# A change to a kernel

A Trainium2 kernel in Tile. Each change is traced through the code before it is run; then its result is given, and at the end why.

## The inputs

From the reference program:

~~~python
D_MODEL = 2048
BATCH = 1
SEQ = 256
DEPTH = 2
HEAD_DIM = 128
MIX_WIDTH = D_MODEL
N_HEADS_A = MIX_WIDTH // (2 * HEAD_DIM)
N_HEADS_B = MIX_WIDTH // (2 * HEAD_DIM)
N_HEADS_C = MIX_WIDTH // HEAD_DIM
N_KV_C = N_HEADS_C // 4
GRID_W = 64
NA_ROW_WIN = 8
NA_COL_WIN = 16
DILATED_BRANCHES = ((128, 1), (512, 4), (2048, 16))
C_RADIUS = 128
BAND_BLOCK = 128
D_FF = 4 * D_MODEL
NORM_EPS = 1e-6
NEG_INF = -1e30
kernel_name = "hybrid_natten_dilated_swa_encoder"
_drawn_inputs = setup_inputs
def setup_inputs(seed: int = 0) -> dict:
    key = jax.random.key(seed)
    ks = jax.random.split(key, 13)
    n_even = (DEPTH + 1) // 2
    n_odd = DEPTH // 2
    d = D_MODEL
    w_even_in = 3 * (N_HEADS_A + N_HEADS_B) * HEAD_DIM
    w_odd_in = (N_HEADS_C + 2 * N_KV_C) * HEAD_DIM
    f32 = jnp.float32
    return {
        'x': jax.random.normal(ks[0], (BATCH, SEQ, d), f32),
        'attn_norm': 1.0 + 0.02 * jax.random.normal(ks[1], (DEPTH, d), f32),
        'mlp_norm': 1.0 + 0.02 * jax.random.normal(ks[2], (DEPTH, d), f32),
        'w_mlp_in': jax.random.normal(ks[3], (DEPTH, d, D_FF), f32) * d ** -0.5,
        'w_mlp_out': jax.random.normal(ks[4], (DEPTH, D_FF, d), f32) * D_FF ** -0.5,
        'even_w_in': jax.random.normal(ks[5], (n_even, d, w_even_in), f32) * d ** -0.5,
        'even_rpb': 0.5 * jax.random.normal(ks[6], (n_even, N_HEADS_A, 2 * NA_ROW_WIN - 1, 2 * NA_COL_WIN - 1), f32),
        'even_w_out': jax.random.normal(ks[7], (n_even, MIX_WIDTH, d), f32) * MIX_WIDTH ** -0.5,
        'odd_w_qkv': jax.random.normal(ks[8], (n_odd, d, w_odd_in), f32) * d ** -0.5,
        'odd_sink': jax.random.normal(ks[9], (n_odd, N_HEADS_C), f32),
        'odd_w_out': jax.random.normal(ks[10], (n_odd, MIX_WIDTH, d), f32) * MIX_WIDTH ** -0.5,
        'final_norm': 1.0 + 0.02 * jax.random.normal(ks[11], (d,), f32),
    }
def setup_inputs(seed=0):
    import zlib
    import numpy as np
    out = dict(_drawn_inputs(seed))
    spreads = {}
    factors = {'attn_norm': 5.169, 'odd_sink': 2.797, 'final_norm': 2.896}
    for name, (base, spread) in spreads.items():
        noise = np.random.default_rng([zlib.crc32(name.encode()), seed]).standard_normal(out[name].shape)
        drawn = base * np.exp(spread * noise) if base else spread * noise
        out[name] = __import__('jax').numpy.asarray(drawn.astype(out[name].dtype))
    for name, factor in factors.items():
        out[name] = (out[name] * factor).astype(out[name].dtype)
    return out
~~~

## The kernel

This version passes the check below.

~~~python
from contextlib import ExitStack
import concourse.bass as bass
import concourse.tile as tile
from concourse import mybir
from concourse.masks import make_identity
from concourse._compat import with_exitstack
F32 = mybir.dt.float32
F32R = mybir.dt.float32r
AF = mybir.ActivationFunctionType
ALU = mybir.AluOpType
AX = mybir.AxisListType
PSUM = bass.MemoryType.PSUM
P = 128
T = 256
D = 2048
KT = D // P
FF = 8192
NH = 16
NKV = 4
GRID = 64
NEG = -1e30
EPS = 1e-6
SCALE = 128.0 ** -0.5
TW = 384
def slopes(n):
    return [2.0 ** (-8.0 * (i + 1) / n) for i in range(n)]
@with_exitstack
def encoder(ctx: ExitStack, tc: tile.TileContext, a: dict, outT: bass.AP):
    nc = tc.nc
    const = ctx.enter_context(tc.tile_pool(name="const", bufs=1))
    raw = ctx.enter_context(tc.tile_pool(name="raw", bufs=3))
    whi = ctx.enter_context(tc.tile_pool(name="whi", bufs=5))
    wlo = ctx.enter_context(tc.tile_pool(name="wlo", bufs=5))
    work = ctx.enter_context(tc.tile_pool(name="work", bufs=3))
    norm = ctx.enter_context(tc.tile_pool(name="norm", bufs=1))
    acc_ps = ctx.enter_context(tc.tile_pool(name="acc_ps", bufs=3, space=PSUM))
    aux_ps = ctx.enter_context(tc.tile_pool(name="aux_ps", bufs=1, space=PSUM))
    xs = const.tile([P, KT, T], F32, name="xs")
    g = const.tile([P, 5, KT], F32, name="g")
    nc.scalar.dma_start(g, a["gains"])
    for i in range(4):
        nc.scalar.dma_start(xs[:, 4 * i:4 * i + 4, :], a["xT"][:, 4 * i:4 * i + 4, :])
    u = const.tile([P, KT, 2, T], F32R, name="u")
    tabs = const.tile([P, 3, TW], F32, name="tabs")
    nc.gpsimd.dma_start(tabs, a["tabs"])
    mask_a = const.tile([P, GRID], F32, name="mask_a")
    nc.gpsimd.dma_start(mask_a, a["mask_a"])
    sink = const.tile([P, NH], F32, name="sink")
    nc.gpsimd.dma_start(sink, a["sink"].partition_broadcast(P))
    ident = const.tile([P, P], F32, name="ident")
    make_identity(nc, ident)
    ones = const.tile([P, P], F32, name="ones")
    nc.vector.memset(ones, 1.0)
    ssq = const.tile([P, T], F32, name="ssq")
    rb = const.tile([P, T], F32, name="rb")
    rb2 = const.tile([P, T], F32, name="rb2")
    def load_unit(src, pieces=2):
        r = raw.tile([P, KT, P], F32, name="r")
        parts = []
        n = KT // pieces
        for i in range(pieces):
            s = slice(i * n, (i + 1) * n)
            if pieces > 2 or i == 0:
                d = s if pieces > 2 else slice(0, KT)
                nc.sync.dma_start(r[:, d, :], src[:, d, :])
            h = whi.tile([P, KT // 2, P], F32R, name="h")
            l = wlo.tile([P, KT // 2, P], F32R, name="l")
            nc.scalar.activation(h[:, :n, :], r[:, s, :], AF.Copy)
            nc.vector.tensor_sub(l[:, :n, :], r[:, s, :], h[:, :n, :].bitcast(F32))
            parts.append((h, l))
        return parts, n
    def unit_matmuls(ps, src, act, first=True, last=True, pieces=2):
        parts, n = load_unit(src, pieces)
        for k in range(KT):
            h, l = parts[k // n]
            nc.tensor.matmul(ps, h[:, k % n, :], act[:, k].rearrange("p a t -> p (a t)"),
                             start=first and k == 0, stop=False)
            nc.tensor.matmul(ps[:, :T], l[:, k % n, :], act[:, k, 0, :],
                             start=False, stop=last and k == KT - 1)
    def joined(ps):
        t = work.tile([P, T], F32, name="t")
        nc.scalar.activation(t, ps[:, T:], AF.Copy)
        z = work.tile([P, T], F32, name="z")
        nc.vector.tensor_add(z, ps[:, :T], t)
        return z
    def split(hi, lo, src):
        nc.scalar.activation(hi, src, AF.Copy)
        nc.vector.tensor_sub(lo, src, hi.bitcast(F32))
    def prepare(k, which, first=False):
        x = xs[:, k, :]
        if which < 4:
            nc.scalar.activation(u[:, k, 0, :], x, AF.Copy, scale=g[:, which, k:k + 1])
            nc.vector.scalar_tensor_tensor(u[:, k, 1, :], x, g[:, which, k:k + 1],
                                           u[:, k, 0, :].bitcast(F32), op0=ALU.mult, op1=ALU.subtract)
        if k == 0:
            nc.scalar.activation(ssq, x, AF.Square)
        else:
            sq = work.tile([P, T], F32, name="sq")
            nc.scalar.activation(sq, x, AF.Square)
            nc.vector.tensor_add(ssq, ssq, sq)
    def finish_norm(squared):
        ps = aux_ps.tile([P, 512], F32, name="m_ps", bufs=2)
        nc.tensor.matmul(ps[:, :T], ones, ssq, start=True, stop=True)
        v = norm.tile([P, T], F32, name="v")
        nc.vector.tensor_scalar(v, ps[:, :T], 1.0 / D, EPS, op0=ALU.mult, op1=ALU.add)
        r0 = norm.tile([P, T], F32, name="r0")
        nc.scalar.activation(r0, v, AF.Ln)
        nc.scalar.activation(r0, r0, AF.Exp, scale=-0.5)
        e = norm.tile([P, T], F32, name="e")
        nc.vector.scalar_tensor_tensor(e, r0, -0.5, r0, op0=ALU.mult, op1=ALU.mult)
        nc.vector.tensor_mul(e, e, v)
        nc.vector.scalar_tensor_tensor(rb, e, 1.5, r0, op0=ALU.add, op1=ALU.mult)
        if squared:
            nc.vector.tensor_mul(rb2, rb, rb)
    def projected(src, scale, pool, name, bufs, pieces=1):
        ps = acc_ps.tile([P, 2 * T], F32, name="acc")
        unit_matmuls(ps, src, u, pieces=pieces)
        z = joined(ps)
        nc.vector.scalar_tensor_tensor(z, z, scale, rb, op0=ALU.mult, op1=ALU.mult)
        return z
    def to_parts(z, pool, name, bufs):
        w = pool.tile([P, 2, T], F32R, name=name, bufs=bufs)
        split(w[:, 0, :], w[:, 1, :], z)
        return w
    def to_rows(z, pool, name, bufs):
        ps = aux_ps.tile([P, 512], F32, name="m_ps", bufs=2)
        for j in range(2):
            nc.tensor.transpose(ps[:, j * P:(j + 1) * P], z[:, j * P:(j + 1) * P], ident)
        w = pool.tile([P, 2, T], F32R, name=name, bufs=bufs)
        split(w[:, 0, :], w[:, 1, :], ps[:, :T])
        return w
    def attend(pool, o, head, q, k, v, biases, sink_col=None):
        s_ps = aux_ps.tile([P, 2, T], F32, name="s_ps", bufs=2)
        for i in range(2):
            qs = slice(i * P, (i + 1) * P)
            for n, (x, y) in enumerate(((0, 0), (0, 1), (1, 0))):
                nc.tensor.matmul(s_ps[:, i, :], q[:, x, qs], k[:, y, :], start=n == 0, stop=n == 2)
        s = pool.tile([P, 2, T], F32, name="s", bufs=2)
        st = pool.tile([P, 8], F32, name="st", bufs=4)
        for i in range(2):
            nc.vector.tensor_tensor_reduce(s[:, i, :], s_ps[:, i, :], biases[i], -1.0, 3e38,
                                           ALU.add, ALU.min, st[:, i:i + 1])
        nm, den = st[:, 0:2], st[:, 2:4]
        if sink_col is not None:
            nc.vector.tensor_scalar(nm, nm, sink_neg[:, head:head + 1], None, op0=ALU.min)
            nc.vector.tensor_scalar(st[:, 4:6], nm, sink_col, None, op0=ALU.add)
            nc.scalar.activation(st[:, 6:8], st[:, 4:6], AF.Exp)
        e = s
        for i in range(2):
            nc.scalar.activation(e[:, i, :], s[:, i, :], AF.Exp, bias=st[:, i:i + 1], scale=-1.0,
                                 accum_out=st[:, 2 + i:3 + i])
        if sink_col is not None:
            nc.vector.tensor_add(den, den, st[:, 6:8])
        rd = pool.tile([P, 2], F32, name="rd", bufs=4)
        nc.vector.reciprocal(rd, den)
        pn = e
        for i in range(2):
            nc.vector.tensor_scalar(pn[:, i, :], e[:, i, :], rd[:, i:i + 1], None, op0=ALU.mult)
        p_ps = aux_ps.tile([P, 2, T], F32, name="p_ps", bufs=1)
        for j in range(2):
            for i in range(2):
                nc.tensor.transpose(p_ps[:, j, i * P:(i + 1) * P], pn[:, i, j * P:(j + 1) * P], ident)
        pt = pool.tile([P, 2, 2, T], F32R, name="pt", bufs=2)
        split(pt[:, 0], pt[:, 1], p_ps)
        o_ps = aux_ps.tile([P, 512], F32, name="m_ps", bufs=2)
        n = 0
        for j in range(2):
            js = slice(j * P, (j + 1) * P)
            for x, y in ((0, 0), (0, 1), (1, 0)):
                nc.tensor.matmul(o_ps[:, :T], v[:, x, js], pt[:, y, j, :], start=n == 0, stop=n == 5)
                n += 1
        split(o[:, head, 0, :], o[:, head, 1, :], o_ps[:, :T])
    def add_to_residual(ps, c, scale=None):
        z = joined(ps)
        if scale is not None:
            nc.vector.tensor_mul(z, z, scale)
        nc.vector.tensor_add(xs[:, c, :], xs[:, c, :], z)
    def project_out(w, o, which):
        for c in range(KT):
            ps = acc_ps.tile([P, 2 * T], F32, name="acc")
            unit_matmuls(ps, w[c], o)
            add_to_residual(ps, c)
            prepare(c, which)
    def toeplitz(pool, slope, which):
        t = pool.tile([P, TW], F32, name="toep", bufs=2)
        nc.vector.scalar_tensor_tensor(t, tabs[:, 0, :], -slope, tabs[:, which, :], op0=ALU.mult, op1=ALU.add)
        return [t[:, P - P * i:P - P * i + T] for i in range(2)]
    def mlp(layer, which_next):
        with tc.tile_pool(name=f"mlp{layer}", bufs=1) as pool:
            for b in range(2):
                hid = pool.tile([P, 2 * KT, 2, T], F32R, name="hid")
                for j in range(2 * KT):
                    ps = acc_ps.tile([P, 2 * T], F32, name="acc")
                    unit_matmuls(ps, a["w_mlp_in"][layer, b * 2 * KT + j], u)
                    z = joined(ps)
                    nc.vector.scalar_tensor_tensor(z, z, 0.0, z, op0=ALU.max, op1=ALU.mult)
                    split(hid[:, j, 0, :], hid[:, j, 1, :], z)
                    if b == 0 and j == 0:
                        finish_norm(True)
                for c in range(KT):
                    ps = acc_ps.tile([P, 2 * T], F32, name="acc")
                    for half in range(2):
                        unit_matmuls(ps, a["w_mlp_out"][layer, b, c, half], hid[:, half * KT:(half + 1) * KT],
                                     first=half == 0, last=half == 1)
                    add_to_residual(ps, c, rb2)
                    if b == 1:
                        prepare(c, which_next)
    for k in range(KT):
        prepare(k, 0)
    with tc.tile_pool(name="attn0", bufs=1) as pool:
        o = pool.tile([P, NH, 2, T], F32R, name="o")
        rel = pool.tile([P, 8, 6, GRID], F32, name="rel")
        for h in range(8):
            rev = pool.tile([P, 6, GRID], F32, name="rev", bufs=2)
            for r in range(2):
                src = bass.AP(tensor=a["rpb"].tensor, offset=a["rpb"].offset + h * 465 + (5 - r) * 31 - 48,
                              ap=[[1, GRID], [31, 6], [1, GRID]])
                nc.gpsimd.dma_start(rev[r * GRID:(r + 1) * GRID], src)
            nc.gpsimd.tensor_tensor(rel[:, h], rev[:, :, ::-1],
                                    mask_a[:, None, :].to_broadcast([P, 6, GRID]), op=ALU.add)
        w = a["even_w_in"]
        sl = slopes(8)
        for h in range(NH):
            base = h if h < 8 else 24 + h - 8
            z = []
            for i, sc in enumerate((SCALE, 1.0, 1.0)):
                ps = acc_ps.tile([P, 2 * T], F32, name="acc")
                unit_matmuls(ps, w[base + 8 * i], u, pieces=4 if h == 0 and i < 2 else 2)
                if h == 0 and i == 0:
                    finish_norm(False)
                zz = joined(ps)
                nc.vector.scalar_tensor_tensor(zz, zz, sc, rb, op0=ALU.mult, op1=ALU.mult)
                if i == 0:
                    q = to_parts(zz, pool, "q", 2)
                elif i == 1:
                    k = to_parts(zz, pool, "k", 2)
                else:
                    v = to_rows(zz, pool, "v", 2)
            if h < 8:
                biases = [rel[:, h, 2 - 2 * i:6 - 2 * i, :].rearrange("p j c -> p (j c)") for i in range(2)]
            else:
                biases = toeplitz(pool, sl[h - 8], 1)
            attend(pool, o, h, q, k, v, biases)
        project_out(a["even_w_out"], o, 1)
    mlp(0, 2)
    with tc.tile_pool(name="attn1", bufs=1) as pool:
        o = pool.tile([P, NH, 2, T], F32R, name="o")
        sink_neg = pool.tile([P, NH], F32, name="sink_neg")
        nc.vector.tensor_scalar(sink_neg, sink, -1.0, None, op0=ALU.mult)
        w = a["odd_w_qkv"]
        sl = slopes(16)
        def head_rows(col, sc):
            ps = acc_ps.tile([P, 2 * T], F32, name="acc")
            unit_matmuls(ps, w[col], u)
            if col == NH:
                finish_norm(False)
            zz = joined(ps)
            nc.vector.scalar_tensor_tensor(zz, zz, sc, rb, op0=ALU.mult, op1=ALU.mult)
            return zz
        for kv in range(NKV):
            k = to_parts(head_rows(NH + kv, 1.0), pool, "k", 2)
            v = to_rows(head_rows(NH + NKV + kv, 1.0), pool, "v", 2)
            for h in range(4 * kv, 4 * kv + 4):
                q = to_parts(head_rows(h, SCALE), pool, "q", 2)
                attend(pool, o, h, q, k, v, toeplitz(pool, sl[h], 2), sink[:, h:h + 1])
        project_out(a["odd_w_out"], o, 3)
    mlp(1, 4)
    finish_norm(False)
    with tc.tile_pool(name="fin", bufs=1) as pool:
        y = pool.tile([P, KT, T], F32, name="y")
        for k in range(KT):
            nc.vector.scalar_tensor_tensor(y[:, k, :], xs[:, k, :], g[:, 4, k:k + 1], rb,
                                           op0=ALU.mult, op1=ALU.mult)
            if k % 4 == 3:
                nc.sync.dma_start(outT[:, k - 3:k + 1, :], y[:, k - 3:k + 1, :])
def _tables(np):
    d = np.abs(np.arange(P)[:, None] - np.arange(TW)[None, :] + P)
    count = (d <= 64).astype(np.int64) + (d % 4 == 0) + (d % 16 == 0)
    tabs = np.zeros((P, 3, TW), np.float32)
    tabs[:, 0] = d
    tabs[:, 1] = np.where(count > 0, np.log(np.maximum(count, 1)), NEG)
    tabs[:, 2] = np.where(d <= 128, 0.0, NEG)
    c = np.arange(P) % GRID
    start = np.clip(c - 8, 0, GRID - 16)
    col = np.arange(GRID)[None, :]
    inside = (col >= start[:, None]) & (col < start[:, None] + 16)
    return tabs, np.where(inside, 0.0, NEG).astype(np.float32)
def _units(np, w):
    k, n = w.shape
    return np.ascontiguousarray(w.reshape(k // P, P, n // P, P).transpose(2, 1, 0, 3))
def kernel(**inputs):
    import numpy as np
    import concourse.bacc as bacc
    from concourse.bass_utils import run_bass_kernel_spmd
    x = {k: np.asarray(v) for k, v in inputs.items()}
    tabs, mask_a = _tables(np)
    gains = np.concatenate([np.stack([x["attn_norm"][i], x["mlp_norm"][i]]) for i in range(2)]
                           + [x["final_norm"][None]])
    host = {
        "xT": x["x"][0].T.reshape(KT, P, T).transpose(1, 0, 2),
        "gains": gains.reshape(5, KT, P).transpose(2, 0, 1),
        "tabs": tabs,
        "mask_a": mask_a,
        "rpb": x["even_rpb"][0][:, :, ::-1],
        "sink": x["odd_sink"][0],
        "even_w_in": _units(np, x["even_w_in"][0]),
        "even_w_out": _units(np, x["even_w_out"][0]),
        "odd_w_qkv": _units(np, x["odd_w_qkv"][0]),
        "odd_w_out": _units(np, x["odd_w_out"][0]),
        "w_mlp_in": np.stack([_units(np, x["w_mlp_in"][i]) for i in range(2)]),
        "w_mlp_out": np.ascontiguousarray(
            x["w_mlp_out"].reshape(2, 2, 2, KT, P, KT, P).transpose(0, 1, 5, 2, 4, 3, 6)),
    }
    nc = bacc.Bacc("TRN2", target_bir_lowering=False, num_devices=1)
    arrays, args = {}, {}
    for name, v in host.items():
        v = np.ascontiguousarray(v)
        arrays[f"in_{name}"] = v
        args[name] = nc.dram_tensor(f"in_{name}", v.shape, mybir.dt.from_np(v.dtype), kind="ExternalInput").ap()
    outT = nc.dram_tensor("outT", (P, KT, T), F32, kind="ExternalOutput").ap()
    with tile.TileContext(nc) as tc:
        encoder(tc, args, outT)
    r = run_bass_kernel_spmd(nc, [arrays], core_ids=[0])
    got = r.results[0]["outT"]
    return np.ascontiguousarray(got.transpose(1, 0, 2).reshape(1, D, T).transpose(0, 2, 1))
~~~

## The check

Each version is built for the chip and then run in the instruction-level simulator with its race detector on. The run must end, and the outputs must be finite and agree with the reference within bounds. A version can fail by a data race, a semaphore race, a deadlock, NaN or inf, wrong values, a read of memory that it has not written, or a refusal by the build. The simulator fills memory that was never written with NaN and refuses most reads of bytes that still belong to an earlier tile. Tile gives a tile its slot at its first write; tiles of one tag take their slots in the order in which the code first writes them, while other ready work may be reordered; a deadlock over slots is found when the kernel is built.

## Change 1, to the kernel above

~~~diff
--- before.py
+++ after.py
@@ -2,7 +2,6 @@
 import concourse.bass as bass
 import concourse.tile as tile
 from concourse import mybir
-from concourse.masks import make_identity
 from concourse._compat import with_exitstack
 F32 = mybir.dt.float32
 F32R = mybir.dt.float32r
@@ -28,251 +27,426 @@
 def encoder(ctx: ExitStack, tc: tile.TileContext, a: dict, outT: bass.AP):
     nc = tc.nc
     const = ctx.enter_context(tc.tile_pool(name="const", bufs=1))
-    raw = ctx.enter_context(tc.tile_pool(name="raw", bufs=3))
+    raw = ctx.enter_context(tc.tile_pool(name="raw", bufs=4))
     whi = ctx.enter_context(tc.tile_pool(name="whi", bufs=5))
     wlo = ctx.enter_context(tc.tile_pool(name="wlo", bufs=5))
     work = ctx.enter_context(tc.tile_pool(name="work", bufs=3))
-    norm = ctx.enter_context(tc.tile_pool(name="norm", bufs=1))
     acc_ps = ctx.enter_context(tc.tile_pool(name="acc_ps", bufs=3, space=PSUM))
     aux_ps = ctx.enter_context(tc.tile_pool(name="aux_ps", bufs=1, space=PSUM))
     xs = const.tile([P, KT, T], F32, name="xs")
+    u = const.tile([P, KT, 2, T], F32R, name="u")
     g = const.tile([P, 5, KT], F32, name="g")
-    nc.scalar.dma_start(g, a["gains"])
-    for i in range(4):
-        nc.scalar.dma_start(xs[:, 4 * i:4 * i + 4, :], a["xT"][:, 4 * i:4 * i + 4, :])
-    u = const.tile([P, KT, 2, T], F32R, name="u")
     tabs = const.tile([P, 3, TW], F32, name="tabs")
-    nc.gpsimd.dma_start(tabs, a["tabs"])
     mask_a = const.tile([P, GRID], F32, name="mask_a")
-    nc.gpsimd.dma_start(mask_a, a["mask_a"])
     sink = const.tile([P, NH], F32, name="sink")
-    nc.gpsimd.dma_start(sink, a["sink"].partition_broadcast(P))
+    sink_neg = const.tile([P, NH], F32, name="sink_neg")
     ident = const.tile([P, P], F32, name="ident")
-    make_identity(nc, ident)
     ones = const.tile([P, P], F32, name="ones")
-    nc.vector.memset(ones, 1.0)
+    eps = const.tile([P, 1], F32, name="eps")
     ssq = const.tile([P, T], F32, name="ssq")
     rb = const.tile([P, T], F32, name="rb")
     rb2 = const.tile([P, T], F32, name="rb2")
-    def load_unit(src, pieces=2):
-        r = raw.tile([P, KT, P], F32, name="r")
+    rcol = const.tile([P, 2], F32, name="rcol")
+    warmed = const.tile([P, 1], F32, name="warmed")
+    nc.scalar.dma_start(g, a["gains"])
+    nc.vector.memset(eps, EPS)
+    nc.vector.memset(ones, 1.0)
+    def warm(func):
+        nc.scalar.activation(warmed, eps, func)
+    warm(AF.Sqrt)
+    AHEAD = 1
+    HALF = KT // 2
+    pending_src = []
+    loaded = []
+    def load_piece(r, src, lo, n):
+        h = whi.tile([P, HALF, P], F32R, name="h")
+        l = wlo.tile([P, HALF, P], F32R, name="l")
+        nc.scalar.activation(h[:, :n, :], r[:, lo:lo + n, :], AF.Copy)
+        nc.vector.tensor_sub(l[:, :n, :], r[:, lo:lo + n, :], h[:, :n, :].bitcast(F32))
+        return h, l
+    def take_unit():
+        while pending_src and len(loaded) <= AHEAD:
+            src = pending_src.pop(0)
+            r = raw.tile([P, KT, P], F32, name="r")
+            nc.sync.dma_start(r, src)
+            loaded.append([load_piece(r, src, i * HALF, HALF) for i in range(2)])
+        return loaded.pop(0)
+    now = [0]
+    tasks = []
+    def later(steps, fn):
+        tasks.append((now[0] + steps, len(tasks), fn))
+        tasks.sort(key=lambda t: t[0])
+    def run_due():
+        while tasks and tasks[0][0] <= now[0]:
+            tasks.pop(0)[2]()
+    def tick():
+        now[0] += 1
+        run_due()
+    def finish_tasks():
+        while tasks:
+            now[0] = max(now[0], tasks[0][0])
+            run_due()
+    def k_range(ps, parts, act, ks, first=True, last=True, summed=False):
+        for k in ks:
+            h, l = parts[k // HALF]
+            start, stop = first and k == 0, last and k == KT - 1
+            if summed:
+                nc.tensor.matmul(ps[:, :T], h[:, k % HALF, :], act[:, k, 0, :], start=start, stop=False)
+                nc.tensor.matmul(ps[:, :T], h[:, k % HALF, :], act[:, k, 1, :], start=False, stop=False)
+            else:
+                nc.tensor.matmul(ps, h[:, k % HALF, :], act[:, k].rearrange("p a t -> p (a t)"),
+                                 start=start, stop=False)
+            nc.tensor.matmul(ps[:, :T], l[:, k % HALF, :], act[:, k, 0, :], start=False, stop=stop)
+            if k % 4 == 3:
+                tick()
+    def unit(done, act, srcs=1, summed=False):
+        ps = acc_ps.tile([P, 2 * T], F32, name="acc")
+        for i in range(srcs):
+            k_range(ps, take_unit(), act[:, i * KT:(i + 1) * KT], range(KT), i == 0, i == srcs - 1, summed)
+        done(ps)
+    def some_units(done, act):
+        ps = [acc_ps.tile([P, 2 * T], F32, name="acc") for _ in done]
         parts = []
-        n = KT // pieces
-        for i in range(pieces):
-            s = slice(i * n, (i + 1) * n)
-            if pieces > 2 or i == 0:
-                d = s if pieces > 2 else slice(0, KT)
-                nc.sync.dma_start(r[:, d, :], src[:, d, :])
-            h = whi.tile([P, KT // 2, P], F32R, name="h")
-            l = wlo.tile([P, KT // 2, P], F32R, name="l")
-            nc.scalar.activation(h[:, :n, :], r[:, s, :], AF.Copy)
-            nc.vector.tensor_sub(l[:, :n, :], r[:, s, :], h[:, :n, :].bitcast(F32))
-            parts.append((h, l))
-        return parts, n
-    def unit_matmuls(ps, src, act, first=True, last=True, pieces=2):
-        parts, n = load_unit(src, pieces)
-        for k in range(KT):
-            h, l = parts[k // n]
-            nc.tensor.matmul(ps, h[:, k % n, :], act[:, k].rearrange("p a t -> p (a t)"),
-                             start=first and k == 0, stop=False)
-            nc.tensor.matmul(ps[:, :T], l[:, k % n, :], act[:, k, 0, :],
-                             start=False, stop=last and k == KT - 1)
+        for i in range(len(done)):
+            parts.append(take_unit())
+            k_range(ps[i], parts[i], act, range(KT - 2))
+        for i in range(len(done)):
+            k_range(ps[i], parts[i], act, range(KT - 2, KT))
+            done[i](ps[i])
     def joined(ps):
-        t = work.tile([P, T], F32, name="t")
+        t = work.tile([P, T], F32, name="t", bufs=2)
         nc.scalar.activation(t, ps[:, T:], AF.Copy)
-        z = work.tile([P, T], F32, name="z")
+        z = work.tile([P, T], F32, name="z", bufs=4)
         nc.vector.tensor_add(z, ps[:, :T], t)
         return z
     def split(hi, lo, src):
         nc.scalar.activation(hi, src, AF.Copy)
         nc.vector.tensor_sub(lo, src, hi.bitcast(F32))
-    def prepare(k, which, first=False):
-        x = xs[:, k, :]
-        if which < 4:
-            nc.scalar.activation(u[:, k, 0, :], x, AF.Copy, scale=g[:, which, k:k + 1])
-            nc.vector.scalar_tensor_tensor(u[:, k, 1, :], x, g[:, which, k:k + 1],
-                                           u[:, k, 0, :].bitcast(F32), op0=ALU.mult, op1=ALU.subtract)
+    def gained(k, which):
+        x, gk = xs[:, k, :], g[:, which, k:k + 1]
+        if which == 4:
+            nc.scalar.activation(x, x, AF.Copy, scale=gk)
+        else:
+            nc.scalar.activation(u[:, k, 0, :], x, AF.Copy, scale=gk)
+            nc.vector.scalar_tensor_tensor(u[:, k, 1, :], x, gk, u[:, k, 0, :].bitcast(F32),
+                                           op0=ALU.mult, op1=ALU.subtract)
+    def squares(k):
         if k == 0:
-            nc.scalar.activation(ssq, x, AF.Square)
+            nc.scalar.activation(ssq, xs[:, k, :], AF.Square)
         else:
-            sq = work.tile([P, T], F32, name="sq")
-            nc.scalar.activation(sq, x, AF.Square)
+            sq = work.tile([P, T], F32, name="sq", bufs=2)
+            nc.scalar.activation(sq, xs[:, k, :], AF.Square)
             nc.vector.tensor_add(ssq, ssq, sq)
-    def finish_norm(squared):
+    norm = {"ready": False, "waiting": []}
+    def finish_norm(last=None, to=None):
         ps = aux_ps.tile([P, 512], F32, name="m_ps", bufs=2)
-        nc.tensor.matmul(ps[:, :T], ones, ssq, start=True, stop=True)
-        v = norm.tile([P, T], F32, name="v")
-        nc.vector.tensor_scalar(v, ps[:, :T], 1.0 / D, EPS, op0=ALU.mult, op1=ALU.add)
-        r0 = norm.tile([P, T], F32, name="r0")
-        nc.scalar.activation(r0, v, AF.Ln)
-        nc.scalar.activation(r0, r0, AF.Exp, scale=-0.5)
-        e = norm.tile([P, T], F32, name="e")
+        parts = [ssq] if last is None else [ssq, last]
+        for j in range(2):
+            for n, part in enumerate(parts):
+                nc.tensor.matmul(ps[:, j:j + 1], part[:, j * P:(j + 1) * P], ones[:, 0:1],
+                                 start=n == 0, stop=n == len(parts) - 1)
+        r0, v, e = (work.tile([P, 2], F32, name=n, bufs=1) for n in ("r0", "v", "e"))
+        nc.scalar.activation(r0, ps[:, :2], AF.Sqrt, bias=eps, scale=1.0 / D)
+        nc.vector.tensor_scalar(v, ps[:, :2], 1.0 / D, EPS, op0=ALU.mult, op1=ALU.add)
+        nc.vector.reciprocal(r0, r0)
         nc.vector.scalar_tensor_tensor(e, r0, -0.5, r0, op0=ALU.mult, op1=ALU.mult)
         nc.vector.tensor_mul(e, e, v)
-        nc.vector.scalar_tensor_tensor(rb, e, 1.5, r0, op0=ALU.add, op1=ALU.mult)
-        if squared:
-            nc.vector.tensor_mul(rb2, rb, rb)
-    def projected(src, scale, pool, name, bufs, pieces=1):
-        ps = acc_ps.tile([P, 2 * T], F32, name="acc")
-        unit_matmuls(ps, src, u, pieces=pieces)
-        z = joined(ps)
-        nc.vector.scalar_tensor_tensor(z, z, scale, rb, op0=ALU.mult, op1=ALU.mult)
-        return z
-    def to_parts(z, pool, name, bufs):
-        w = pool.tile([P, 2, T], F32R, name=name, bufs=bufs)
-        split(w[:, 0, :], w[:, 1, :], z)
-        return w
-    def to_rows(z, pool, name, bufs):
-        ps = aux_ps.tile([P, 512], F32, name="m_ps", bufs=2)
+        nc.vector.scalar_tensor_tensor(rcol, e, 1.5, r0, op0=ALU.add, op1=ALU.mult)
+        diag = work.tile([P, 2, P], F32, name="diag", bufs=1)
         for j in range(2):
-            nc.tensor.transpose(ps[:, j * P:(j + 1) * P], z[:, j * P:(j + 1) * P], ident)
-        w = pool.tile([P, 2, T], F32R, name=name, bufs=bufs)
-        split(w[:, 0, :], w[:, 1, :], ps[:, :T])
-        return w
-    def attend(pool, o, head, q, k, v, biases, sink_col=None):
-        s_ps = aux_ps.tile([P, 2, T], F32, name="s_ps", bufs=2)
-        for i in range(2):
-            qs = slice(i * P, (i + 1) * P)
-            for n, (x, y) in enumerate(((0, 0), (0, 1), (1, 0))):
-                nc.tensor.matmul(s_ps[:, i, :], q[:, x, qs], k[:, y, :], start=n == 0, stop=n == 2)
-        s = pool.tile([P, 2, T], F32, name="s", bufs=2)
-        st = pool.tile([P, 8], F32, name="st", bufs=4)
-        for i in range(2):
-            nc.vector.tensor_tensor_reduce(s[:, i, :], s_ps[:, i, :], biases[i], -1.0, 3e38,
-                                           ALU.add, ALU.min, st[:, i:i + 1])
-        nm, den = st[:, 0:2], st[:, 2:4]
-        if sink_col is not None:
-            nc.vector.tensor_scalar(nm, nm, sink_neg[:, head:head + 1], None, op0=ALU.min)
-            nc.vector.tensor_scalar(st[:, 4:6], nm, sink_col, None, op0=ALU.add)
-            nc.scalar.activation(st[:, 6:8], st[:, 4:6], AF.Exp)
-        e = s
-        for i in range(2):
-            nc.scalar.activation(e[:, i, :], s[:, i, :], AF.Exp, bias=st[:, i:i + 1], scale=-1.0,
-                                 accum_out=st[:, 2 + i:3 + i])
-        if sink_col is not None:
-            nc.vector.tensor_add(den, den, st[:, 6:8])
-        rd = pool.tile([P, 2], F32, name="rd", bufs=4)
-        nc.vector.reciprocal(rd, den)
-        pn = e
-        for i in range(2):
-            nc.vector.tensor_scalar(pn[:, i, :], e[:, i, :], rd[:, i:i + 1], None, op0=ALU.mult)
-        p_ps = aux_ps.tile([P, 2, T], F32, name="p_ps", bufs=1)
+            nc.vector.tensor_scalar(diag[:, j, :], ident, rcol[:, j:j + 1], None, op0=ALU.mult)
+        def along():
+            out = aux_ps.tile([P, 512], F32, name="m_ps", bufs=2)
+            nc.tensor.matmul(out[:, :T], ones, diag.rearrange("p j t -> p (j t)"), start=True, stop=True)
+            to(out[:, :T])
+        return along
+    def norm_for_heads():
+        def to(r):
+            nc.vector.tensor_copy(rb, r)
+            norm["ready"] = True
+            while norm["waiting"]:
+                norm["waiting"].pop(0)()
+        later(2, finish_norm(to=to))
+        warm(AF.Exp)
+    def norm_for_mlp():
+        def to(r):
+            nc.scalar.activation(rb2, r, AF.Square)
+        later(2, finish_norm(to=to))
+        norm["ready"] = False
+    def head_parts(pool, name, bufs, scale, keep):
+        def done(ps):
+            z = joined(ps)
+            def rest():
+                nc.vector.scalar_tensor_tensor(z, z, scale, rb, op0=ALU.mult, op1=ALU.mult)
+                w = pool.tile([P, 2, T], F32R, name=name, bufs=bufs)
+                split(w[:, 0, :], w[:, 1, :], z)
+                keep.append(w)
+            if norm["ready"]:
+                rest()
+            else:
+                norm["waiting"].append(rest)
+        return done
+    def value_pair(pool, keep):
+        ps = acc_ps.tile([P, 2, T], F32, name="acc")
+        for half in range(2):
+            parts = take_unit()
+            for kk in range(HALF):
+                k = half * HALF + kk
+                h, l = (w.rearrange("p k c -> p (k c)")[:, (kk % 4) * T:(kk % 4 + 1) * T] for w in parts[kk // 4])
+                for j in range(2):
+                    js = slice(j * P, (j + 1) * P)
+                    for n, (x, y) in enumerate(((0, h), (0, l), (1, h))):
+                        nc.tensor.matmul(ps[:, j, :], u[:, k, x, js], y,
+                                         start=k == 0 and j == 0 and n == 0,
+                                         stop=k == KT - 1 and n == 2, skip_group_check=True)
+                if kk % 2 == 1:
+                    tick()
+        assert norm["ready"]
+        w = pool.tile([P, 2, 2, T], F32R, name="v", bufs=1)
         for j in range(2):
+            nc.scalar.activation(w[:, 0, j, :], ps[:, j, :], AF.Copy, scale=rcol[:, j:j + 1])
+            nc.vector.scalar_tensor_tensor(w[:, 1, j, :], ps[:, j, :], rcol[:, j:j + 1],
+                                           w[:, 0, j, :].bitcast(F32), op0=ALU.mult, op1=ALU.subtract)
+        keep.append(w)
+    def attend(pool, o, head, q, k, v, side, biases, sunk=False):
+        def scores():
+            if not q or not k:
+                later(1, scores)
+                return
+            qh, kh, bias = q[0], k[0], biases()
+            s_ps = aux_ps.tile([P, 2, T], F32, name="s_ps", bufs=2)
             for i in range(2):
-                nc.tensor.transpose(p_ps[:, j, i * P:(i + 1) * P], pn[:, i, j * P:(j + 1) * P], ident)
-        pt = pool.tile([P, 2, 2, T], F32R, name="pt", bufs=2)
-        split(pt[:, 0], pt[:, 1], p_ps)
-        o_ps = aux_ps.tile([P, 512], F32, name="m_ps", bufs=2)
-        n = 0
-        for j in range(2):
-            js = slice(j * P, (j + 1) * P)
-            for x, y in ((0, 0), (0, 1), (1, 0)):
-                nc.tensor.matmul(o_ps[:, :T], v[:, x, js], pt[:, y, j, :], start=n == 0, stop=n == 5)
-                n += 1
-        split(o[:, head, 0, :], o[:, head, 1, :], o_ps[:, :T])
-    def add_to_residual(ps, c, scale=None):
-        z = joined(ps)
-        if scale is not None:
-            nc.vector.tensor_mul(z, z, scale)
-        nc.vector.tensor_add(xs[:, c, :], xs[:, c, :], z)
-    def project_out(w, o, which):
-        for c in range(KT):
-            ps = acc_ps.tile([P, 2 * T], F32, name="acc")
-            unit_matmuls(ps, w[c], o)
-            add_to_residual(ps, c)
-            prepare(c, which)
+                qs = slice(i * P, (i + 1) * P)
+                for n, (x, y) in enumerate(((0, 0), (0, 1), (1, 0))):
+                    nc.tensor.matmul(s_ps[:, i, :], qh[:, x, qs], kh[:, y, :], start=n == 0, stop=n == 2)
+            s = pool.tile([P, 2, T], F32, name="s", bufs=2)
+            st = pool.tile([P, 8], F32, name="st", bufs=4)
+            rd = pool.tile([P, 2], F32, name="rd", bufs=4)
+            for i in range(2):
+                nc.vector.tensor_tensor_reduce(s[:, i, :], s_ps[:, i, :], bias[i], -1.0, 3e38,
+                                               ALU.add, ALU.min, st[:, i:i + 1])
+            nm, den = st[:, 0:2], st[:, 2:4]
+            if sunk:
+                nc.vector.tensor_scalar(nm, nm, sink_neg[:, head:head + 1], None, op0=ALU.min)
+            for i in range(2):
+                nc.scalar.activation(s[:, i, :], s[:, i, :], AF.Exp, bias=st[:, i:i + 1], scale=-1.0,
+                                     accum_out=st[:, 2 + i:3 + i])
+            if sunk:
+                nc.scalar.activation(st[:, 6:8], nm, AF.Exp, bias=sink[:, head:head + 1])
+                nc.vector.tensor_add(den, den, st[:, 6:8])
+            nc.vector.reciprocal(rd, den)
+            for i in range(2):
+                nc.vector.tensor_scalar(s[:, i, :], s[:, i, :], rd[:, i:i + 1], None, op0=ALU.mult)
+            later(LAG_P, lambda: weights(s))
+        def weights(s):
+            p_ps = aux_ps.tile([P, 2, T], F32, name="p_ps", bufs=1)
+            for j in range(2):
+                for i in range(2):
+                    nc.tensor.transpose(p_ps[:, j, i * P:(i + 1) * P], s[:, i, j * P:(j + 1) * P], ident)
+            pt = pool.tile([P, 2, 2, T], F32R, name="pt", bufs=2)
+            split(pt[:, 0], pt[:, 1], p_ps)
+            state["pt"] = pt
+            state["at"] = now[0]
+            try_values()
+        def try_values():
+            if not v:
+                later(1, try_values)
+            else:
+                later(LAG_O, values)
+        def values():
+            pt, vv = state["pt"], v[0]
+            o_ps = aux_ps.tile([P, 512], F32, name="m_ps", bufs=2)
+            n = 0
+            for j in range(2):
+                for x, y in ((0, 0), (0, 1), (1, 0)):
+                    nc.tensor.matmul(o_ps[:, :T], vv[:, x, j, side * P:(side + 1) * P], pt[:, y, j, :],
+                                     start=n == 0, stop=n == 5)
+                    n += 1
+            split(o[:, head, 0, :], o[:, head, 1, :], o_ps[:, :T])
+        state = {}
+        later(LAG_S, scores)
+    LAG_S, LAG_P, LAG_O = 3, 4, 3
+    def project_out(o, which):
+        def done(c):
+            def fn(ps):
+                z = joined(ps)
+                nc.vector.tensor_add(xs[:, c, :], xs[:, c, :], z)
+                gained(c, which)
+                squares(c)
+            return fn
+        some_units([done(c) for c in range(3)], o)
+        warm(AF.Sqrt)
+        for c in range(3, KT):
+            unit(done(c), o)
     def toeplitz(pool, slope, which):
-        t = pool.tile([P, TW], F32, name="toep", bufs=2)
-        nc.vector.scalar_tensor_tensor(t, tabs[:, 0, :], -slope, tabs[:, which, :], op0=ALU.mult, op1=ALU.add)
-        return [t[:, P - P * i:P - P * i + T] for i in range(2)]
+        def fn():
+            t = pool.tile([P, TW], F32, name="toep", bufs=2)
+            nc.vector.scalar_tensor_tensor(t, tabs[:, 0, :], -slope, tabs[:, which, :],
+                                           op0=ALU.mult, op1=ALU.add)
+            return [t[:, P - P * i:P - P * i + T] for i in range(2)]
+        return fn
     def mlp(layer, which_next):
         with tc.tile_pool(name=f"mlp{layer}", bufs=1) as pool:
             for b in range(2):
                 hid = pool.tile([P, 2 * KT, 2, T], F32R, name="hid")
-                for j in range(2 * KT):
-                    ps = acc_ps.tile([P, 2 * T], F32, name="acc")
-                    unit_matmuls(ps, a["w_mlp_in"][layer, b * 2 * KT + j], u)
-                    z = joined(ps)
-                    nc.vector.scalar_tensor_tensor(z, z, 0.0, z, op0=ALU.max, op1=ALU.mult)
-                    split(hid[:, j, 0, :], hid[:, j, 1, :], z)
-                    if b == 0 and j == 0:
-                        finish_norm(True)
+                def hidden(j):
+                    def fn(ps):
+                        z = joined(ps)
+                        nc.vector.scalar_tensor_tensor(z, z, 0.0, z, op0=ALU.max, op1=ALU.mult)
+                        split(hid[:, j, 0, :], hid[:, j, 1, :], z)
+                    return fn
+                def added(c, final):
+                    def fn(ps):
+                        z = ps[:, :T] if final else joined(ps)
+                        y = work.tile([P, T], F32, name="y", bufs=1)
+                        nc.vector.tensor_mul(y, z, rb2)
+                        nc.vector.tensor_add(xs[:, c, :], xs[:, c, :], y)
+                        if b == 1:
+                            if final:
+                                gained_last()
+                            elif which_next == 4:
+                                squares(c)
+                                gained(c, which_next)
+                            else:
+                                gained(c, which_next)
+                                squares(c)
+                    return fn
+                if b == 0:
+                    some_units([hidden(0), hidden(1)], u)
+                    later(2, norm_for_mlp)
+                for j in range(2 if b == 0 else 0, 2 * KT):
+                    unit(hidden(j), u)
                 for c in range(KT):
-                    ps = acc_ps.tile([P, 2 * T], F32, name="acc")
-                    for half in range(2):
-                        unit_matmuls(ps, a["w_mlp_out"][layer, b, c, half], hid[:, half * KT:(half + 1) * KT],
-                                     first=half == 0, last=half == 1)
-                    add_to_residual(ps, c, rb2)
-                    if b == 1:
-                        prepare(c, which_next)
-    for k in range(KT):
-        prepare(k, 0)
+                    final = which_next == 4 and b == 1 and c == KT - 1
+                    unit(added(c, final), hid, srcs=2, summed=final)
+    w0, w1 = a["even_w_in"], a["odd_w_qkv"]
+    for p in range(8):
+        base = 2 * p if p < 4 else 24 + 2 * (p - 4)
+        for i in range(2):
+            pending_src.extend([w0[base + i], w0[base + 8 + i]])
+        pending_src.extend([a["even_w_v"][p, i] for i in range(2)])
+    pending_src.extend([a["even_w_out"][c] for c in range(KT)])
+    def mlp_units(layer):
+        for b in range(2):
+            pending_src.extend([a["w_mlp_in"][layer, b * 2 * KT + j] for j in range(2 * KT)])
+            pending_src.extend([a["w_mlp_out"][layer, b, c, i] for c in range(KT) for i in range(2)])
+    mlp_units(0)
+    for p in range(2):
+        pending_src.extend([w1[NH + 2 * p + i] for i in range(2)])
+        pending_src.extend([a["odd_w_v"][p, i] for i in range(2)])
+        pending_src.extend([w1[8 * p + i] for i in range(8)])
+    pending_src.extend([a["odd_w_out"][c] for c in range(KT)])
+    mlp_units(1)
+    STARTERS = 3
+    GROUPS = ((0, 2), (2, 4), (4, 8), (8, 12), (12, 16))
+    starters = [pending_src.pop(0) for _ in range(STARTERS)]
+    sps = [acc_ps.tile([P, 2 * T], F32, name="acc") for _ in range(STARTERS)]
+    rs = [raw.tile([P, KT, P], F32, name="r") for _ in range(STARTERS)]
+    for k0, k1 in GROUPS:
+        nc.sync.dma_start(xs[:, k0:k1, :], a["xT"][:, k0:k1, :])
+        for r, src in zip(rs, starters):
+            nc.sync.dma_start(r[:, k0:k1, :], src[:, k0:k1, :])
+    nc.sync.dma_start(ident, a["ident"])
+    nc.sync.dma_start(mask_a, a["mask_a"])
+    hl = [None] * STARTERS
+    for k0, k1 in GROUPS:
+        ks = slice(k0 % HALF, (k1 - 1) % HALF + 1)
+        if k0 % HALF == 0:
+            hl = [(whi.tile([P, HALF, P], F32R, name="h"), wlo.tile([P, HALF, P], F32R, name="l"))
+                  for _ in range(STARTERS)]
+        for i in range(STARTERS):
+            split(hl[i][0][:, ks, :], hl[i][1][:, ks, :], rs[i][:, k0:k1, :])
+            if i == 0:
+                for k in range(k0, k1):
+                    gained(k, 0)
+        for i in range(STARTERS):
+            h, l = hl[i]
+            for k in range(k0, k1):
+                nc.tensor.matmul(sps[i], h[:, k % HALF, :], u[:, k].rearrange("p a t -> p (a t)"),
+                                 start=k == 0, stop=False)
+                nc.tensor.matmul(sps[i][:, :T], l[:, k % HALF, :], u[:, k, 0, :], start=False, stop=k == KT - 1)
+    def some_squares(gi):
+        def fn():
+            for k in range(4 * gi, 4 * gi + 4):
+                squares(k)
+        return fn
+    for gi in range(4):
+        later(1 + gi, some_squares(gi))
+    later(8, norm_for_heads)
     with tc.tile_pool(name="attn0", bufs=1) as pool:
         o = pool.tile([P, NH, 2, T], F32R, name="o")
-        rel = pool.tile([P, 8, 6, GRID], F32, name="rel")
-        for h in range(8):
-            rev = pool.tile([P, 6, GRID], F32, name="rev", bufs=2)
+        sl = slopes(8)
+        def grid_bias(h):
+            def fn():
+                rel = rels[h]
+                return [rel[:, 2 - 2 * i:6 - 2 * i, :].rearrange("p j c -> p (j c)") for i in range(2)]
+            return fn
+        rels = []
+        def make_grid_bias(h):
+            rev = pool.tile([P, 6, GRID], F32, name="rev", bufs=1)
             for r in range(2):
                 src = bass.AP(tensor=a["rpb"].tensor, offset=a["rpb"].offset + h * 465 + (5 - r) * 31 - 48,
                               ap=[[1, GRID], [31, 6], [1, GRID]])
-                nc.gpsimd.dma_start(rev[r * GRID:(r + 1) * GRID], src)
-            nc.gpsimd.tensor_tensor(rel[:, h], rev[:, :, ::-1],
-                                    mask_a[:, None, :].to_broadcast([P, 6, GRID]), op=ALU.add)
-        w = a["even_w_in"]
-        sl = slopes(8)
-        for h in range(NH):
-            base = h if h < 8 else 24 + h - 8
-            z = []
-            for i, sc in enumerate((SCALE, 1.0, 1.0)):
-                ps = acc_ps.tile([P, 2 * T], F32, name="acc")
-                unit_matmuls(ps, w[base + 8 * i], u, pieces=4 if h == 0 and i < 2 else 2)
-                if h == 0 and i == 0:
-                    finish_norm(False)
-                zz = joined(ps)
-                nc.vector.scalar_tensor_tensor(zz, zz, sc, rb, op0=ALU.mult, op1=ALU.mult)
-                if i == 0:
-                    q = to_parts(zz, pool, "q", 2)
-                elif i == 1:
-                    k = to_parts(zz, pool, "k", 2)
-                else:
-                    v = to_rows(zz, pool, "v", 2)
-            if h < 8:
-                biases = [rel[:, h, 2 - 2 * i:6 - 2 * i, :].rearrange("p j c -> p (j c)") for i in range(2)]
-            else:
-                biases = toeplitz(pool, sl[h - 8], 1)
-            attend(pool, o, h, q, k, v, biases)
-        project_out(a["even_w_out"], o, 1)
+                nc.sync.dma_start(rev[r * GRID:(r + 1) * GRID], src)
+            rel = pool.tile([P, 6, GRID], F32, name="rel", bufs=4)
+            nc.gpsimd.tensor_tensor(rel, rev[:, :, ::-1], mask_a[:, None, :].to_broadcast([P, 6, GRID]),
+                                    op=ALU.add)
+            rels.append(rel)
+        for h in range(2):
+            make_grid_bias(h)
+        nc.sync.dma_start(tabs, a["tabs"])
+        nc.sync.dma_start(sink, a["sink"].partition_broadcast(P))
+        nc.gpsimd.tensor_scalar(sink_neg, sink, -1.0, None, op0=ALU.mult)
+        for p in range(8):
+            q, k, v = [[], []], [[], []], []
+            for i in range(2):
+                for j, (dst, name, sc) in enumerate(((q, "q", SCALE), (k, "k", 1.0))):
+                    done = head_parts(pool, name, 2, sc, dst[i])
+                    if p == 0 and 2 * i + j < STARTERS:
+                        done(sps[2 * i + j])
+                    else:
+                        unit(done, u)
+                h = 2 * p + i
+                attend(pool, o, h, q[i], k[i], v, i,
+                       grid_bias(h) if h < 8 else toeplitz(pool, sl[h - 8], 1))
+            if p < 3:
+                for h in range(2 * p + 2, 2 * p + 4):
+                    make_grid_bias(h)
+            value_pair(pool, v)
+        project_out(o, 1)
+        finish_tasks()
     mlp(0, 2)
     with tc.tile_pool(name="attn1", bufs=1) as pool:
         o = pool.tile([P, NH, 2, T], F32R, name="o")
-        sink_neg = pool.tile([P, NH], F32, name="sink_neg")
-        nc.vector.tensor_scalar(sink_neg, sink, -1.0, None, op0=ALU.mult)
-        w = a["odd_w_qkv"]
         sl = slopes(16)
-        def head_rows(col, sc):
-            ps = acc_ps.tile([P, 2 * T], F32, name="acc")
-            unit_matmuls(ps, w[col], u)
-            if col == NH:
-                finish_norm(False)
-            zz = joined(ps)
-            nc.vector.scalar_tensor_tensor(zz, zz, sc, rb, op0=ALU.mult, op1=ALU.mult)
-            return zz
-        for kv in range(NKV):
-            k = to_parts(head_rows(NH + kv, 1.0), pool, "k", 2)
-            v = to_rows(head_rows(NH + NKV + kv, 1.0), pool, "v", 2)
-            for h in range(4 * kv, 4 * kv + 4):
-                q = to_parts(head_rows(h, SCALE), pool, "q", 2)
-                attend(pool, o, h, q, k, v, toeplitz(pool, sl[h], 2), sink[:, h:h + 1])
-        project_out(a["odd_w_out"], o, 3)
+        for p in range(2):
+            k, v = [[], []], []
+            done = [head_parts(pool, "k", 2, 1.0, k[i]) for i in range(2)]
+            if p == 0:
+                some_units(done, u)
+                later(2, norm_for_heads)
+            else:
+                for i in range(2):
+                    unit(done[i], u)
+            value_pair(pool, v)
+            for i in range(8):
+                h = 8 * p + i
+                q = []
+                unit(head_parts(pool, "q", 2, SCALE, q), u)
+                attend(pool, o, h, q, k[i // 4], v, i // 4, toeplitz(pool, sl[h], 2), True)
+        project_out(o, 3)
+        finish_tasks()
+    last_sq = work.tile([P, T], F32, name="last_sq", bufs=1)
+    def gained_last():
+        nc.scalar.activation(last_sq, xs[:, KT - 1, :], AF.Square)
+        gained(KT - 1, 4)
     mlp(1, 4)
-    finish_norm(False)
-    with tc.tile_pool(name="fin", bufs=1) as pool:
-        y = pool.tile([P, KT, T], F32, name="y")
-        for k in range(KT):
-            nc.vector.scalar_tensor_tensor(y[:, k, :], xs[:, k, :], g[:, 4, k:k + 1], rb,
-                                           op0=ALU.mult, op1=ALU.mult)
-            if k % 4 == 3:
-                nc.sync.dma_start(outT[:, k - 3:k + 1, :], y[:, k - 3:k + 1, :])
+    def to(r):
+        for k0, k1 in ((0, 1), (1, 2)) + tuple((k, k + 2) for k in range(2, KT, 2)):
+            ks = slice(k0, k1)
+            nc.vector.tensor_mul(xs[:, ks, :], xs[:, ks, :], r[:, None, :].to_broadcast([P, k1 - k0, T]))
+            nc.sync.dma_start(outT[:, ks, :], xs[:, ks, :])
+    finish_norm(last_sq, to)()
 def _tables(np):
     d = np.abs(np.arange(P)[:, None] - np.arange(TW)[None, :] + P)
     count = (d <= 64).astype(np.int64) + (d % 4 == 0) + (d % 16 == 0)
@@ -288,6 +462,10 @@
 def _units(np, w):
     k, n = w.shape
     return np.ascontiguousarray(w.reshape(k // P, P, n // P, P).transpose(2, 1, 0, 3))
+def _value_units(np, w):
+    k, n = w.shape
+    return np.ascontiguousarray(
+        w.reshape(2, KT // 2, P, n // T, T).transpose(3, 0, 2, 1, 4).reshape(n // T, 2, P, KT, P))
 def kernel(**inputs):
     import numpy as np
     import concourse.bacc as bacc
@@ -301,9 +479,12 @@
         "gains": gains.reshape(5, KT, P).transpose(2, 0, 1),
         "tabs": tabs,
         "mask_a": mask_a,
+        "ident": np.eye(P, dtype=np.float32),
         "rpb": x["even_rpb"][0][:, :, ::-1],
         "sink": x["odd_sink"][0],
         "even_w_in": _units(np, x["even_w_in"][0]),
+        "even_w_v": np.concatenate([_value_units(np, x["even_w_in"][0][:, c:c + 1024]) for c in (2048, 5120)]),
+        "odd_w_v": _value_units(np, x["odd_w_qkv"][0][:, 2560:]),
         "even_w_out": _units(np, x["even_w_out"][0]),
         "odd_w_qkv": _units(np, x["odd_w_qkv"][0]),
         "odd_w_out": _units(np, x["odd_w_out"][0]),
~~~

### Trace

1. Hunks in order.
 - Import: `make_identity` goes; `ident` becomes a DMA of a host array.
 - Pools: `raw` 3→4, `norm` gone, new `const` tiles `sink_neg`, `eps`, `rcol`, `warmed`.
 - Loading: `take_unit` with `pending_src` and one unit of lookahead; `h`/`l` keep 5 slots.
 - Build-time task clock: `later`, `tick`, `run_due`. `k_range` ticks after k = 3, 7, 11, 15.
 - `some_units` holds `k_range(..., range(KT - 2))` apart from `range(KT - 2, KT)`.
 - `finish_norm`: column statistics, Sqrt, a diagonal broadcast through PE.
 - `value_pair`: token-major V for two heads in one `acc` bank, one start flag.
 - `attend` in three delayed parts, lags 3, 4, 3. `rel` 4 slots, `rev` 1.
 - `mlp` final unit, `last_sq`, in-place output scaling, three host arrays.

2. Space. Before: const about 58496 B, raw 24576, h+l 40960, work 9216, norm 3072, attn0 76032 (o 32768, rel 12288, rev 3072, q/k/v 12288, s 4096, st+rd 256, pt 8192, toep 3072), in all 212352. After: const 58656, raw 32768, h+l 40960, work 11360 (t 2048, z 4096, sq 2048, three small 96, diag, y, last_sq 3072), attn0 68352 (o 32768, rel 6144, rev 1536, q/k/v 12288, s 4096, st+rd 256, pt 8192, toep 3072), in all 212096. With mlp: 143744 + 65536 = 209280. Both are under the about 208 KiB of the Trainium skill's SBUF page. PSUM: 3 + 2 + 2 + 1 = 8 banks. It fits.

3. Does `finish_norm` compute the same number? `part[:, j*P:(j+1)*P]` as the stationary operand against `ones[:, 0:1]` gives sums per token in column j. Group j=0 is complete before j=1 starts, so clearing the bits loses nothing. `ones`.T @ `diag` gives `rcol` along the free axis on every partition. `ident` is loaded by `nc.sync.dma_start(ident, a["ident"])` before the first task runs. Correct.

4. `value_pair`. Only k=0, j=0, n=0 has `start`. It clears the bits of the whole bank over four quadrants, so the first j=1 write overwrites and later ones add, as the Trainium skill's PSUM page allows for disjoint columns. Layout: `_value_units` gives [pair, half, p, kk, 256]; `parts[kk // 4]` holds 4×256 = 1024 elements, and the slice `(kk % 4) * T` matches. Column starts 2048, 5120 and 2560 are units 16, 40 and 20. Correct.

5. Clock, attn0, pair 0. Starters do not tick. k1's unit ticks 1..4: squares groups at 1, 2, 3, 4. `scores` of head 0 is due at 3 and retries because `q` is empty. `value_pair` ticks 5..12: `norm_for_heads` at 8, `along` at 10. There the four waiting `rest` calls run; four `z` slots hold exactly four tiles. `assert norm["ready"]` holds at 12. Scores at 10, weights at 14, values at 17.

6. Middle pair, start t: q at t+4, k at t+8, scores t+11, second q t+12, second k t+16, scores t+19, weights t+15 and t+23. V is appended after tick t+24, seen at t+25, so both `values` run at t+28. pt (2), v (1, next at t+48), q/k (2) and s (2) hold. `rel` for 4, 5 is made at time 28, after the scores of 0, 1 at 10; for 6, 7 at 52, after those of 2, 3 at 23 and 31.

7. Does attn0's `project_out` read `o` too early? Heads 14, 15 are written at tick t+28, four ticks after the last `value_pair`. `some_units` ticks three times per unit over k=0..13, so tick four falls in the second unit. k=14 and 15 are read only after nine ticks. Closed for this layer.

8. Slots under `some_units` with three units. Tiles are u0a, u0b, u1a, u1b, u2a, then u2b takes u0a's slot and u3a would take u0b's, if slots rotate. u3a's copy then waits for ps[0]'s k=15 matmul. That matmul needs u0b and `o`; the PE work in between needs u2a, u2b and, in attn1, head 15's transposes, whose `s` is made at an earlier tick. None needs ACT work behind u3a. No cycle.

9. attn1, first trips. `some_units(done, u)` over two heads leaves both in `waiting`, since `norm_for_mlp` sets ready False. `norm_for_heads` falls 2 ticks into `value_pair`, `along` 2 ticks later, so the assertion holds at tick 8. Pair 1's third `k` comes 4 ticks after head 7's q, when head 7's scores (3 ticks) are out; its new v at +16 follows head 7's values at +10.

10. attn1, last trip: does `project_out(o, 3)` read `o[:, 15]` too early? Let head 15's q unit end at T; the queue order now is `unit(...)`, then `attend(...)`, with no `value_pair` after it.
 - `later(LAG_S, scores)`: T+3. `q` and `k` are filled, no retry.
 - `later(LAG_P, lambda: weights(s))`: T+7.
 - `try_values` finds `v` filled: `later(LAG_O, values)`: T+10.
 - `some_units`: unit 0 ticks T+1, T+2, T+3 (k=3, 7, 11); unit 1 T+4, T+5, T+6; unit 2 T+7, T+8, T+9.
 - `k_range(ps[0], parts[0], act, range(KT - 2, KT))`: k=14 has no tick. k=15 issues its two matmuls on `act[:, 15]` and only then meets `if k % 4 == 3: tick()`, which becomes T+10.
 
 So `values` for head 15, whose `split(o[:, head, 0, :], o[:, head, 1, :], ...)` is the only writer of `o[:, 15]`, is traced after ps[0] has read it. Head 14's values come at T-4+10 = T+6, in time.

11. Could another line write `o[:, 15]` of this tile earlier, or an edge repair it? The attn1 `o` is a new tile of a new pool; its writers are the sixteen `values` calls. A later write after a traced read is only a WAR, so the write is held behind the read. The bytes lie in space that the closed mlp pool used. The read therefore meets unwritten or foreign bytes on every schedule.

12. Remaining places. The final unit with `summed` adds hi·hi, hi·lo, lo·hi into `ps[:, :T]`; ssq holds k 0..14 and `last_sq` k 15. `squares(c)` precedes the in-place gain for `which_next == 4`. `exp(nm + sink)` equals the former two-step form. `pending_src` order matches consumption with three starters popped. The final product takes one PSUM input only. All close.

13. Weighing: one fault, certain and independent of schedule: ps[0] of the odd layer's output projection reads head 15's `o`, one tick before it is written. Attn0 escapes because its last `value_pair` delays the projection. The forecast is a read of memory never written or still holding an earlier tile's data; if that read were let through, NaN or stale data would follow in channel block 0.

Verdict before the run: it reads memory that it has not written, or goes out of bounds (chance of passing: 4 in 100).

### Result

The version read memory that it had not written, or went out of bounds.

~~~text
RuntimeError: Attempt to read data for sbuf tensor o_10551 (id: 1490) accessed memory that's potentially conflicting with
  - hid_7396 (line 291, id: 1042)
~~~

## Trying a fix

Step 10 found this fault. `o_10551` is the attn1 `o`, whose `o[:, 15]` is still unwritten when ps[0] reads it; `hid_7396` is an mlp `hid` whose old bytes lie there. A repair must trace head 15's `values` before ps[0]'s closing matmuls.

~~~diff
--- before.py
+++ after.py
@@ -109,4 +109,6 @@
         parts = []
         for i in range(len(done)):
+            if i == len(done) - 1:
+                finish_tasks()
             parts.append(take_unit())
             k_range(ps[i], parts[i], act, range(KT - 2))
~~~

At T+6 `finish_tasks()` traces head 15's weights and values, so `o[:, 15]` is written before any k=15 matmul. It stands before the last `take_unit()`: u3a's copy, which would wait for ps[0]'s k=15 matmul if slots rotate, is traced behind that ACT work, so no slot cycle is expected. Attn0 is already at t+30 with its tasks done, and the two-unit callers have none pending. No tile is added. A second fault hidden behind this one remains the main risk. Chance of passing: 87 in 100.

The patched version passed the check.

The run confirms that the patched version passes in the simulator; it was not run on a chip. It does not prove the slot argument about u3a. The patch cures the fault. It gives up the lags that put head 15's `weights` at T+7, in unit 2, and its `values` at T+10, after ps[0]'s read: both are now traced together before unit 2. Setting `LAG_P` to 3 would bring `values` to T+9, which is in time by the count of ticks, but its `split` would then be traced behind u3a's copy. That setting was not run.

## Why change 1 failed

The deciding rule is that a read depends only on a write already traced; a write traced later waits for the read instead. It follows from the code's order, in which delayed functions are traced only when the build-time clock reaches them. Before change 1, `attend` wrote its head of `o` inline, before `project_out` was traced. A chip would be harmed too: the program multiplies stale bytes into `ps[0]`. No chip run shows this.

The trace in hindsight. The forecast was right. Step 10 decided it by its count of ticks, and step 11 tied the bytes to the closed mlp pool. Recounted and holding: the space totals 212096 and 209280, the pair timing t+11, t+19 and t+28, head 14 at T+6, and attn0's write at its fourth tick.

The pass of the patched version, which keeps the `value_pair` flags and the `z` slots, bears out steps 4 and 5 in the simulator only. For step 8 it shows only that the three-unit slots do not deadlock in the patched order, where head 15's work comes before u3a's copy. The trace named no second fault, and the run showed none.

To carry over. When a change moves writers into tasks delayed by a build-time clock, count the ticks from each producer to the first read of its block, for each caller separately, and note whether the tick comes before or after the reading instruction.
